# A change to a kernel

A Trainium2 kernel in raw Bass. Each change is traced through the code before it is run; then its result is given, and at the end why.

## The inputs

From the reference program:

~~~python
D_MODEL = 2048
BATCH = 1
SEQ = 128
DEPTH = 1
DEC_BATCH = 1
DEC_SEQ = 128
PAST_LEN = 128
GRID_W = 64
GLA_W = D_MODEL // 2
CONV_W = D_MODEL - GLA_W
GLA_HEADS = 4
DV_HEAD = GLA_W // GLA_HEADS
DK_HEAD = DV_HEAD // 2
GLA_DK = GLA_HEADS * DK_HEAD
GATE_RANK = 16
GATE_TAU = 16.0
CHUNK = 64
CONV_K = 31
N_EXPERTS = 16
N_GROUPS = 4
EXPERTS_PER_GROUP = N_EXPERTS // N_GROUPS
TOP_K = 2
MOE_FF = D_MODEL // 2
EXPERT_BLOCK = 128
DEEPNORM_ALPHA = (2 * DEPTH) ** 0.25
DEEPNORM_BETA = (8 * DEPTH) ** -0.25
EPS = 1e-5
V_START = 2 * GLA_DK
V_END = V_START + GLA_W
SPLIT_POINTS = (GLA_DK, 2 * GLA_DK, V_END, V_END + GLA_W, V_END + GLA_W + GATE_RANK, V_END + GLA_W + 2 * GATE_RANK)
IN_COLS = SPLIT_POINTS[-1] + 2 * CONV_W
kernel_name = 'hybrid_gla_conformer_moe_diffusion_step'
~~~

The reference program's inputs, by name, type and shape:

~~~text
x_prompt: float32 [1, 128, 2048]
x_sample: float32 [1, 128, 2048]
state_gla: float32 [1, 1, 2, 4, 128, 256]
c: float32 [1, 2048]
c_ctx: float32 [2048]
w_mod: float32 [1, 2048, 12288]
b_mod: float32 [1, 12288]
w_in: float32 [1, 2048, 5152]
w_gate_up: float32 [1, 2, 16, 512]
b_gate: float32 [1, 2, 512]
gla_norm_g: float32 [1, 1024]
w_dw: float32 [1, 31, 1024]
b_dw: float32 [1, 1024]
conv_ln_g: float32 [1, 1024]
conv_ln_b: float32 [1, 1024]
w_out: float32 [1, 2048, 2048]
ln1_g: float32 [1, 2048]
ln1_b: float32 [1, 2048]
ln2_g: float32 [1, 2048]
ln2_b: float32 [1, 2048]
w_router: float32 [2048, 16]
b_router: float32 [16]
w_e_gate: float32 [1, 16, 2048, 1024]
w_e_up: float32 [1, 16, 2048, 1024]
w_e_down: float32 [1, 16, 1024, 2048]
~~~

## The kernel

This version passes the check below. Parts that the changes do not touch are left out, as marked.

~~~python
from contextlib import ExitStack
import concourse.bass as bass
from concourse import mybir
ALU = mybir.AluOpType
ACT = mybir.ActivationFunctionType
F32 = mybir.dt.float32
I32 = mybir.dt.int32
U32 = mybir.dt.uint32
AX = mybir.AxisListType
P = 128
G = 2
D = 2048
KT = D // P
BANK = 512
NQ = D // BANK
# ... lines 16 to 23 stand in the diff
RANK = 16
NE, NGRP, PER = 16, 4, 4
FF = 1024
FT = FF // P
# ... lines 28 to 31 left out
SLOTS = 8
UNIT = 2048
# ... lines 34 to 39 left out
U_BANKS = (5, 6, 0, 5)
BACK_BANKS = ((6, 0), (1, 6))
H2T_BANKS = (0, 1, 2, 7)
STEP_UNITS = 24
# ... lines 44 to 56 stand in the diff
                y_prompt, y_sample, new_state):
    with ExitStack() as ctx:
        def sb(name, shape, dt=F32):
            return ctx.enter_context(nc.sbuf_tensor(name, shape, dt))
        def sem(name):
            return ctx.enter_context(nc.semaphore(name))
        ps = [ctx.enter_context(nc.psum_tensor(f"bank{i}", [P, BANK], F32)) for i in range(8)]
        ring = sb("ring", [P, SLOTS, UNIT])
        xres = sb("xres", [P, G, D])
# ... lines 66 to 72 stand in the diff
        gcol = sb("gcol", [P, 3, CC])
        tapT = sb("tapT", [P, CC, 32])
        wr = sb("wr", [P, KT, NE])
        br = sb("br", [P, NE])
        bcol = sb("bcol", [P, 2, NQ, NQ])
        modcol = sb("modcol", [P, 2, NQ, NQ, 2])
        decay = sb("decay", [P, 2, 2, HEADS])
# ... lines 80 to 86 stand in the diff
            for d in dims:
                n *= d
            v = t[:, at:at + n]
            if len(dims) == 2:
                return v.rearrange("p (a b) -> p a b", a=dims[0])
            if len(dims) == 3:
                return v.rearrange("p (a b c) -> p a b c", a=dims[0], b=dims[1])
            return v
# ... lines 95 to 104 left out
        taprow = part(arena, 4096, 1024)
        posb = part(arena, 6144, D)
        rows = arena[0:88, 8192:8192 + P]
        h2 = part(arena, 0, G, D)
# ... lines 109 to 119 stand in the diff
        qTt = part(work, 3072, 2, HEADS, P)
        smid = part(work, 4096, 2, HEADS, DV)
        sig = part(work, 4096, G, 1024)
# ... lines 123 to 125 left out
        modpart = part(work, 0, 2, BANK)
        grelu = part(work, 0, 2, BANK)
        segrow = part(work, 3072, BANK)
# ... lines 129 to 149 stand in the diff
        used = sem("weights_used")
        s_zero = sem("zeroed")
        s_const, s_rows, s_tap, s_wz, s_wgu, s_s0, s_wr, s_bmod, s_ln, s_lnb, s_ln2 = [
            sem(n) for n in ("const_in", "rows_in", "taps_in", "wz_in", "wgu_in", "s0_in", "router_in",
                             "bmod_in", "ln1_in", "ln1_bcast_in", "ln2_bcast_in")]
        s_x = [sem("x_prompt_in"), sem("x_sample_in")]
        silu_c = sem("cond_silu")
        rows_ps, tap_ps, cond_rdy, tap_rdy, xpos = [sem(n) for n in (
            "rows_ps", "tap_ps", "cond_ready", "tap_ready", "pos_added")]
        xT_ps, xT_ev, part_ev, col_ps, bcol_rdy, col_rdy, h_dve, h_act = [sem(n) for n in (
            "xT_ps", "xT_evacuated", "modpart_evacuated", "modcol_ps", "bcol_ready", "modcol_ready",
            "h1_prompt", "h1_sample")]
        seg_out, seg_add, seg_dve = [sem(n) for n in ("seg_out", "seg_added", "seg_evacuated")]
        z_ps, z_ev, gate_ps, gate_out, gate_rdy = [sem(n) for n in (
            "z_ps", "z_evacuated", "gate_ps", "gate_out", "gate_ready")]
        ev = [sem(f"pass{i}_evacuated") for i in range(PASSES_IN)]
        uT_ps, uT_ev, conv_c, back_ps, back_var, back_sd, back_ev = [sem(n) for n in (
            "uT_ps", "uT_evacuated", "conv_chain", "conv_back_ps", "conv_var", "conv_sd", "conv_normed")]
        a_ps, a_exp, a_rdy, at_ps, at_ev, kv_ps, kv_ev, kv2_ps, o_ps, o_sq, o_rdy = [sem(n) for n in (
            "decays_ps", "decays_exp", "qk_decayed", "attn_ps", "attn_masked", "kv_ps", "state_mid", "kv2_ps",
            "o_ps", "o_rms", "o_ready")]
        fin_rdy, state_out = sem("final_state_ready"), sem("state_out")
        yT_ps, yT_ev, cT_ps, cT_ev = [sem(n) for n in ("yT_ps", "yT_evacuated", "cT_ps", "cT_evacuated")]
        g1_in, mod2_in, row2 = [sem(n) for n in ("g1_broadcast", "ln1_mod_broadcast", "ln1_mod_rows")]
        m_ev, ln_v, ln_s, xn_rdy, h2_rdy, h2T_ps, h2T_v, h2T_s, lg_ps = [sem(n) for n in (
            "m_evacuated", "ln1_var", "ln1_sd", "x_normed", "h2_ready", "h2T_ps", "h2T_dve", "h2T_act", "logits_ps")]
# ... lines 176 to 189 stand in the diff
        def pass_bank(p, i):
            return (4 * p + i) % 7
        def pass_end(p):
# ... lines 193 to 219 stand in the diff
            n = 0
            def unit(dst, src):
                nonlocal n
                if n >= SLOTS:
                    sp.wait_ge(used, n - SLOTS + 1)
                sp.dma_start(dst, src).then_inc(slot[n % SLOTS], 16)
# ... lines 226 to 252 left out
            def expert(t, e):
                for i in range(STEP_UNITS):
                    sl = i % SLOTS
                    r = i // 2
                    if i < 16:
                        w = w_e_gate if i % 2 == 0 else w_e_up
                        src = w[0, e, r * 256:(r + 1) * 256, :].rearrange("(i p) n -> p i n", i=2)
                        dst = ring[:, sl, :].rearrange("p (i n) -> p i n", i=2)
                    else:
                        src = w_e_down[0, e, (i - 16) * P:(i - 15) * P, :]
                        dst = ring[:, sl, :]
                    sp.wait_ge(used, t * STEP_UNITS + (PRE_UNITS + i - SLOTS + 1))
                    sp.dma_start(dst, src).then_inc(slot[sl], 16)
# ... lines 266 to 269 left out
            with sp.Fori(0, MAX_EXTRA) as j:
                go = sp.value_load(steps[0:1, 3, bass.ds(j + NE, 1)], min_val=0, max_val=1)
# ... lines 272 to 275 left out
        def _(pool):
# ... lines 277 to 283 left out
            def add_segment(s):
                pool.wait_ge(seg_out, s - 1)
                nc.gpsimd.tensor_tensor(modrow[:, s - 2, :], modrow[:, s - 2, :], segrow, ALU.add).then_inc(seg_add, 1)
            gates(1)
            pool.wait_ge(s_bmod, 32)
            add_segment(2)
            gates(0)
# ... lines 291 to 301 stand in the diff
                nc.gpsimd.tensor_tensor(xres[:, g, :], xres[:, g, :], lng, ALU.mult).then_inc(pch, 1)
            for g in range(G):
                pool.wait_ge(pch, g + 1)
                nc.gpsimd.tensor_tensor(xres[:, g, :], xres[:, g, :], lnb, ALU.add).then_inc(x1_rdy, 1)
# ... lines 306 to 319 stand in the diff
            pool.wait_ge(t_gain, 1)
            nc.gpsimd.tensor_tensor(acc[:, 0, :], acc[:, 0, :], lnb, ALU.add).then_inc(t_out[0], 1)
        @block.scalar
        def _(act):
            n = 0
            def link(ins):
                nonlocal n
# ... lines 327 to 333 stand in the diff
            act.dma_start(rows[32:40, :], r128(gla_norm_g[0])).then_inc(s_rows, 16)
            act.dma_start(rows[40:48, :], r128(conv_ln_g[0])).then_inc(s_rows, 16)
            act.dma_start(rows[48:56, :], r128(conv_ln_b[0])).then_inc(s_rows, 16)
            act.dma_start(rows[56:88, :], r128(b_mod[0, 0:2 * D])).then_inc(s_rows, 16)
            act.dma_start(taprow[0:TAPS, :], w_dw[0]).then_inc(s_tap, 16)
            act.dma_start(taprow[TAPS:TAPS + 1, :], b_dw).then_inc(s_tap, 16)
            act.dma_start(xres[:, 0, :], x_prompt[0]).then_inc(s_x[0], 16)
            act.dma_start(xres[:, 1, :], x_sample[0]).then_inc(s_x[1], 16)
# ... lines 342 to 344 left out
            for g in range(G):
                act.dma_start(modrow[g:97 + g:32, :, :], mod_rows[:, 2:6, :]).then_inc(s_bmod, 16)
            for i, w in enumerate((ln1_g, ln1_b)):
                for g in range(G):
                    act.dma_start(lnrow[g:97 + g:32, i, :], w[0].rearrange("(q j) -> q j", q=NQ)).then_inc(s_ln, 16)
# ... lines 350 to 373 left out
            def gates(g, banks):
                if g == 0:
                    act.wait_ge(gate_rdy, 2)
                for d in range(2):
                    dst = gg[:, g, d, :]
# ... lines 379 to 432 left out
            def broadcast(dst, place, signal):
                for g in range(G):
                    for q in range(NQ):
                        r = 32 * q + g
                        act.dma_start(dst[:, g, q * BANK:(q + 1) * BANK],
                                      modrow[r:r + 1, place, :].unsqueeze(1).broadcast_to([1, P, BANK])).then_inc(signal, 16)
# ... lines 439 to 454 left out
            act.wait_ge(h2_rdy, 2)
            act.dma_start(lng, ln1_g[0].partition_broadcast(P)).then_inc(s_lnb, 16)
            act.dma_start(lnb, ln1_b[0].partition_broadcast(P)).then_inc(s_lnb, 16)
            act.wait_ge(lmax, 1)
# ... lines 459 to 504 stand in the diff
                                     bias=small[:, 63:64]).then_inc(t_sd, 1)
            act.wait_ge(t_out[0], 1)
            act.dma_start(y_prompt[0], acc[:, 0, :]).then_inc(out_s, 16)
            for i in range(2):
                cs = slice(i * D // 2, (i + 1) * D // 2)
                act.wait_ge(t_out[1], i + 1)
                act.dma_start(y_sample[0, :, cs], acc[:, 1, cs]).then_inc(out_s, 16)
            act.wait_ge(out_s, 48)
        @block.tensor
        def _(pe):
            n = 0
            mm = nc.tensor.matmul
            tr = nc.tensor.transpose
            def arrive():
                pe.wait_ge(slot[n % SLOTS], 16 * (n // SLOTS + 1))
            pe.wait_ge(s_const, 16)
            pe.wait_ge(s_rows, 96)
            pe.wait_ge(silu_c, 1)
            tr(ps[6][:, 0:88], rows[:, :], ident[0:88, 0:88]).then_inc(rows_ps, 1)
# ... lines 524 to 558 left out
            def wide_pass(bank, us=range(PASS_UNITS), before=None, after=None):
                nonlocal n
                for u in us:
                    arrive()
                    for i in range(2):
                        kt = 2 * u + i
                        for k in range(4):
                            if before and kt == 0:
                                before(k)
                            g, hf = divmod(k, 2)
# ... lines 569 to 578 left out
            for b in range(8):
# ... lines 580 to 584 left out
                for i in range(4):
                    kt = 4 * (b % 4) + i
# ... lines 587 to 746 left out
            for i in range(G * 8):
                g, kt = divmod(i, 8)
# ... lines 749 to 756 left out
            for g in range(G):
                pe.wait_ge(h2_rdy, g + 1)
                for b in range(4):
                    if g:
                        pe.wait_ge((h2T_v, h2T_s)[b % 2], b // 2 + 1)
                    for i in range(4):
                        kt = 4 * b + i
# ... lines 764 to 773 left out
                last.then_inc(lg_ps, 1)
# ... lines 775 to 779 left out
            mm(ps[5][:, NE:2 * NE], ones, s_g[0], start=False, stop=True)
            mm(ps[5][:, 32:48], ones, s_g[0], start=True, stop=False)
            last = mm(ps[5][:, 32:48], ones, s_g[1], start=False, stop=True)
# ... lines 783 to 883 stand in the diff
            v = nc.vector
            def link(ins):
                nonlocal n
                n += 1
                ins.then_inc(dch, 1)
                dve.wait_ge(dch, n)
# ... lines 890 to 917 left out
            for qb in range(NQ):
# ... lines 919 to 924 left out
                for j in range(NQ):
                    kt = NQ * qb + j
# ... lines 927 to 930 left out
            for i in range(4):
                g, hf = divmod(i, 2)
                dve.wait_ge(ev[0], i + 1)
                cs = slice(hf * BANK, (hf + 1) * BANK)
# ... lines 935 to 942 left out
            for c0 in range(0, CC, 2):
                for k in range(TAPS):
                    for cc in (c0, c0 + 1):
                        src = uT[:, cc, :, k:k + P]
# ... lines 947 to 1030 left out
            for p in range(2):
                dve.wait_ge(used, PRE_UNITS - SEG_UNITS + (p - 1) * PASS_UNITS)
                for g in range(G):
                    for hf in range(2):
                        q = 2 * p + hf
                        cs = slice(q * BANK, (q + 1) * BANK)
                        ins = v.tensor_tensor(g1b[:, g, cs], ps[4 * p + 2 * g + hf][:, :], g1b[:, g, cs], ALU.mult)
                        ins.then_inc(m_ev, 1)
                        dve.wait_ge(m_ev, 4 * p + 2 * g + hf + 1)
                        link(v.scalar_tensor_tensor(xres[:, g, cs], xres[:, g, cs], ALPHA, g1b[:, g, cs], ALU.mult, ALU.add))
                        v.bn_stats(stats[:, g, q, :], xres[:, g, cs]).then_inc(dch, 1)
# ... lines 1042 to 1045 left out
            for g in range(G):
# ... lines 1047 to 1052 left out
                v.scalar_tensor_tensor(h2[:, g, :], h2[:, g, :], small[:, 42 + g:43 + g], B2b[:, g, :],
                                       ALU.mult, ALU.add).then_inc(h2_rdy, 1)
                for b in range(2):
                    dve.wait_ge(h2T_ps, 4 * g + 2 * b + 1)
                    v.tensor_copy(hT[:, 8 * b:8 * b + 4, g * P:(g + 1) * P],
                                  ps[H2T_BANKS[2 * b]][:, :].rearrange("p (k t) -> p k t", k=4)).then_inc(h2T_v, 1)
# ... lines 1059 to 1065 stand in the diff
            f3 = lambda i: rt[:, i, 0:32].rearrange("p (a b) -> p a b", b=PER)
            f8 = lambda i: rt[:, 13, 8 * i:8 * i + 8]
            b4 = lambda a: a.unsqueeze(2).broadcast_to([P, a.shape[1], PER])
            bN = lambda a: a.unsqueeze(2).broadcast_to([P, G, NE])
            g16 = lambda i: rt[:, i, 0:32].rearrange("p (g e) -> p g e", g=G)
            dve.wait_ge(s_wr, 32)
            dve.wait_ge(lg_ps, 2)
# ... lines 1073 to 1102 left out
            link(v.tensor_scalar(f(7), f(7), -1.0, None, ALU.add))
            ex = lambda i: extra[:, i, :].rearrange("p (j e) -> p j e", j=MAX_EXTRA)
            exs = lambda i: extra[:, i, 0:MAX_EXTRA]
            jn = lambda a: a.unsqueeze(1).broadcast_to([P, MAX_EXTRA, NE])
# ... lines 1107 to 1116 stand in the diff
                    link(v.tensor_copy(rt[:, b, 0:sh], rt[:, a, 0:sh]))
                    link(v.tensor_tensor(rt[:, b, sh:width], rt[:, a, sh:width], rt[:, a, 0:width - sh], ALU.add))
# ... lines 1119 to 1224 stand in the diff
                    dve.wait_ge(t_sd, 1)
                    link(v.reciprocal(small[:, 42:43], small[:, 40:41]))
                    v.tensor_scalar(acc[:, 0, :], acc[:, 0, :], small[:, 36:37], small[:, 42:43],
                                    ALU.subtract, ALU.mult).then_inc(t_nrm, 1)
            dve.wait_ge(s_ln2, 32)
            dve.wait_ge(t_sd, 2)
            link(v.reciprocal(small[:, 43:44], small[:, 41:42]))
            for i in range(2):
                cs = slice(i * D // 2, (i + 1) * D // 2)
# ... lines 1234 to 1240 left out
def _constants():
# ... lines 1242 to 1246 left out
    t[:, C_INCF:C_INCF + P] = np.where(same & (s <= m), -1 / TAU, 0.0)
    t[:, C_RESTF:C_RESTF + P] = np.where(same & (s > m), -1 / TAU, 0.0)
    t[:, C_INCB:C_INCB + P] = np.where(same & (s >= m), -1 / TAU, 0.0)
# ... lines 1250 to 1265 stand in the diff
    pr = (tok // 64).astype(np.float32)[:, None] * omega
    pc = (tok % 64).astype(np.float32)[:, None] * omega
    pos = np.concatenate([np.sin(pr), np.cos(pr), np.sin(pc), np.cos(pc)], axis=-1).astype(np.float32)
    return t, pos
def kernel(**inputs):
# ... lines 1271 to 1276 left out
    table, pos = _constants()
# ... lines 1278 to 1287 left out
~~~

## The check

Each version is built for the chip and then run in the instruction-level simulator with its race detector on. The run must end, and the outputs must be finite and agree with the reference within bounds. A version can fail by a data race, a semaphore race, a deadlock, NaN or inf, wrong values, a read of memory that it has not written, or a refusal by the build. The simulator fills memory that was never written with NaN and refuses most reads of bytes that still belong to an earlier tile. The race detector takes semaphore waits and drains, with what follows from them, as order. Queue order serves between TensorE's matmuls and transposes, except in the row-tile case below; on another engine it does not order a compute instruction's write after an earlier compute instruction's read, whatever the distance. It also counts as data races, when nothing orders them, two engines on one PSUM bank and 32-partition quadrant, reads included; two matmuls from different row tiles of one tiling mode into one bank and quadrant; and two Pool instructions in which different Q7 cores both read or both write the same 16 partitions, the cores being counted from each operand's start partition. A wait on an engine's compute instruction covers its earlier compute instructions. Most reads of SBUF or PSUM bytes last written under another tensor's name are refused, padding included.

## Change 1, to the kernel above

~~~diff
--- before.py
+++ after.py
@@ -16,8 +16,7 @@
 HEADS, DK, DV = 4, 128, 256
 HALF = 64
 CAP = 128
-BLK = 32
-NBLK = CAP // BLK
+ONE, TWO = 32, 64
 CONV_W = 1024
 CC = CONV_W // P
 TAPS, PAD = 31, 15
@@ -44,13 +43,15 @@
 PRE_UNITS = 6 * SEG_UNITS + (PASSES_IN + 2) * PASS_UNITS
 MAX_EXTRA = G * P * 2 // (CAP + 1)
 NSTEP = NE + MAX_EXTRA
-C_ID, C_INCF, C_RESTF, C_INCB, C_RESTB, C_BEFORE, C_ONES, C_IOTA, C_SEL = [P * i for i in range(9)]
+C_ID, C_INCF, C_RESTF, C_INCB, C_RESTB, C_BEFORE, C_ONES, C_SEL = [P * i for i in range(8)]
 C_SUM = C_SEL + 8 * P
 C_KEY = C_SUM + 2
 C_J = C_KEY + 32
 C_EXP = C_J + 16 * MAX_EXTRA
-C_OFF = C_EXP + NSTEP + 1
-C_END = C_OFF + NSTEP + 1
+C_E = C_EXP + NSTEP + 1
+C_FOLD = C_E + NE
+C_TAB = C_FOLD + 64
+C_END = C_TAB + 4 * P
 def hybrid_step(nc, x_prompt, x_sample, state_gla, c, c_ctx, w_mod, b_mod, w_in, w_gate_up, b_gate,
                 gla_norm_g, w_dw, b_dw, conv_ln_g, conv_ln_b, w_out, ln1_g, ln1_b, ln2_g, ln2_b,
                 w_router, b_router, w_e_gate, w_e_up, w_e_down, table, pos,
@@ -66,7 +67,7 @@
         hT = sb("hT", [P, KT, G * P])
         arena = sb("arena", [P, 5 * 2048])
         work = sb("work", [P, 10720])
-        const = sb("const", [P, C_END])
+        const = sb("const", [P, C_TAB])
         modrow = sb("modrow", [P, 4, BANK])
         lnrow = sb("lnrow", [P, 2, BANK])
         condT = sb("condT", [P, KT, 32])
@@ -80,7 +81,7 @@
         small = sb("small", [P, 64])
         stats = sb("stats", [P, G, NQ, 6])
         rt = sb("rt", [P, 14, 32])
-        extra = sb("extra", [P, 10, NE * MAX_EXTRA])
+        extra = sb("extra", [P, 4, NE * MAX_EXTRA])
         steps = sb("steps", [P, 5, NSTEP + 1], I32)
         def part(t, at, *dims):
             n = 1
@@ -109,11 +110,7 @@
         acc = part(arena, 4096, G, D)
         g2b = part(arena, 0, G, D)
         g1b = part(arena, 4096, G, D)
-        wsel = part(arena, 8192, G, CAP)
-        wselT = part(arena, 8448, G, P)
-        hTm = part(arena, 8704, NBLK, 2, P)
-        hTf = part(arena, 8704, FT, P)
-        wselN = part(arena, 9728, G, P)
+        yf = part(arena, 8192, D)
         kTt = part(work, 0, 2, HEADS, P)
         kdec = part(work, 1024, 2, BANK)
         attnT = part(work, 2048, 2, HEADS, P)
@@ -129,21 +126,24 @@
         G2b = part(work, 0, G, D)
         B2b = part(work, 4096, G, D)
         XT = part(work, 0, KT, CAP)
-        ye = part(work, 2048, NBLK, BANK)
-        hs = part(work, 8704, 2, 256)
-        hh = part(work, 9216, 2, 256)
-        hs1, hh1 = part(work, 8704, BANK), part(work, 9216, BANK)
-        sel = part(work, 9728, G, CAP)
-        yf = part(hT[:, :, :].rearrange("p k t -> p (k t)"), 0, D)
+        hs = part(work, 2048, 2, BANK)
+        hh = part(work, 3072, 2, BANK)
         lng = part(work, 4096, D)
         lnb = part(work, 6144, D)
         junk = part(work, 8192, BANK)
+        hT8 = part(work, 8192, FT, P)
+        hTs = part(work, 8192, 4, 2 * ONE)
+        places = part(work, 9216, 4 * P)
+        sel = part(work, 9728, G, CAP)
+        wsel = part(work, 9984, G, CAP)
+        wselT = part(work, 10240, G, P)
         ident = const[:, C_ID:C_ID + P]
         incl = [const[:, C_INCF:C_INCF + P], const[:, C_INCB:C_INCB + P]]
         rest = [const[:, C_RESTF:C_RESTF + P], const[:, C_RESTB:C_RESTB + P]]
         before = const[:, C_BEFORE:C_BEFORE + P]
         ones = const[:, C_ONES:C_ONES + P]
-        iota = const[:, C_IOTA:C_IOTA + P]
+        experts = const[:, C_E:C_E + NE]
+        fold = const[:, C_FOLD:C_FOLD + 64]
         pick = lambda g, q: const[:, C_SEL + (2 * q + g) * P:C_SEL + (2 * q + g + 1) * P]
         key4 = const[:, C_KEY:C_KEY + 32]
         slot = [sem(f"slot{i}") for i in range(SLOTS)]
@@ -176,14 +176,13 @@
         lmax, lexp, sel_rdy, rk_ps, tab_rdy = [sem(n) for n in (
             "logit_max", "logit_exp", "selected", "rank_ps", "steps_ready")]
         dch, ach = sem("dve_chain"), sem("act_chain")
-        st_onehot, st_sel, st_gath, st_wTp, st_wN, st_wT, st_xv = [sem(n) for n in (
-            "step_onehot", "step_weights", "step_gather_ps", "step_wT_ps", "step_wN", "step_wT", "step_x")]
-        st_cmb, st_add = sem("step_combine_ps"), sem("step_added")
-        bk_hs, bk_h, bk_hTp, bk_hT, bk_y, bk_yf = [sem(n) for n in (
-            "block_silu", "block_h", "block_hT_ps", "block_hT", "block_y", "block_y_by_slot")]
-        x1_rdy, added, g2_ps, g2_ev, t_g2f, t_base, t_mul, t_var, t_sd, t_nrm, t_gain, out_s = [sem(n) for n in (
-            "x1_ready", "all_but_last_step_added", "g2_ps", "g2_evacuated", "tail_g2_f", "tail_base",
-            "tail_last_g2_f", "tail_var", "tail_sd", "tail_normed", "tail_gained", "out_done")]
+        st_sel, st_gath, st_wTp, st_wN, st_xv, st_cmb, st_add = [sem(n) for n in (
+            "step_selected", "step_gather_ps", "step_wT_ps", "step_wT", "step_x", "step_combine_ps", "step_added")]
+        bk_a, bk_v, bk_hTp, bk_hT, bk_y = [sem(n) for n in (
+            "block_gate", "block_up", "block_hT_ps", "block_hT", "block_y")]
+        s_tab = sem("places_in")
+        x1_rdy, added, g2_ps, g2_ev, t_var, t_sd, t_nrm, t_gain, out_s = [sem(n) for n in (
+            "x1_ready", "all_steps_added", "g2_ps", "g2_evacuated", "tail_var", "tail_sd", "tail_normed", "tail_gained", "out_done")]
         t_out = [sem("y_prompt_ready"), sem("y_sample_ready")]
         pch = sem("pool_chain")
         wmod2, win2, wout2 = w_mod[0], w_in[0], w_out[0]
@@ -193,27 +192,20 @@
             return 2 * SEG_UNITS + PASS_UNITS + 2 * PASS_UNITS * p - (1 if p else 0)
         def seg_slice(q):
             return slice(32 * q, 32 * q + 32)
-        def for_steps(eng, expert, blocks, full):
-            def step(t):
-                nb = eng.value_load(steps[0:1, 1, bass.ds(t, 1)], min_val=1, max_val=NBLK)
-                b0 = eng.value_load(steps[0:1, 2, bass.ds(t, 1)], min_val=0, max_val=NBLK * NSTEP)
-                expert(t, b0)
-                for v in range(1, NBLK + 1):
-                    with eng.If(nb == v):
-                        if v < NBLK:
-                            blocks(t, b0, v)
-                        else:
-                            full(t, b0)
+        def for_steps(eng, head, one, two, four):
             eng.wait_ge(tab_rdy, 1)
-            with eng.Fori(0, NE) as e:
-                step(e)
-            eng.wait_ge(tab_rdy, 2)
-            total = eng.value_load(steps[0:1, 4, 0:1], min_val=NE, max_val=NSTEP)
-            with eng.If(total > NE):
-                with eng.Fori(0, MAX_EXTRA) as j:
-                    go = eng.value_load(steps[0:1, 3, bass.ds(j + NE, 1)], min_val=0, max_val=1)
-                    with eng.If(go > 0):
-                        step(j + NE)
+            with nc.Fori(0, NSTEP, 1, engines=bass.OrderedEngineSet([eng.engine]), head_slot={eng.engine: 0}) as t:
+                go = eng.value_load(steps[0:1, 3, bass.ds(t, 1)], min_val=0, max_val=1)
+                with eng.If(go > 0):
+                    size = eng.value_load(steps[0:1, 1, bass.ds(t, 1)], min_val=1, max_val=3)
+                    head(t)
+                    with eng.If(size < 2):
+                        one(t)
+                    with eng.If(size == 2):
+                        two(t)
+                    with eng.If(size > 2):
+                        four(t)
+                    eng.wait_ge(tab_rdy, 2)
         block = ctx.enter_context(nc.Block())
         @block.sync
         def _(sp):
@@ -291,11 +283,6 @@
             add_segment(3)
             pool.wait_ge(ln_v, 2)
             nc.gpsimd.memset(acc, 0.0).then_inc(st_add, 8)
-            nc.gpsimd.memset(wselT, 0.0).then_inc(st_wT, 1)
-            pool.wait_ge(h2_rdy, 2)
-            nc.gpsimd.memset(ye, 0.0).then_inc(bk_y, 1)
-            pool.wait_ge(lg_ps, 2)
-            nc.gpsimd.memset(yf, 0.0).then_inc(bk_yf, 64)
             pool.wait_ge(xn_rdy, 2)
             pool.wait_ge(s_lnb, 32)
             for g in range(G):
@@ -306,14 +293,6 @@
             for g in range(G):
                 pool.wait_ge(x1_rdy, g + 1)
                 nc.gpsimd.tensor_scalar(xres[:, g, :], xres[:, g, :], ALPHA, None, ALU.mult).then_inc(pch, 1)
-            pool.wait_ge(added, 1)
-            for q in range(NQ):
-                cs = slice(q * BANK, (q + 1) * BANK)
-                pool.wait_ge(g2_ev, NQ + q + 1)
-                nc.gpsimd.tensor_tensor(acc[:, 1, cs], acc[:, 1, cs], g2b[:, 1, cs], ALU.mult).then_inc(t_g2f, 1)
-                pool.wait_ge(t_g2f, q + 1)
-                pool.wait_ge(pch, 2 * G)
-                nc.gpsimd.tensor_tensor(acc[:, 1, cs], acc[:, 1, cs], xres[:, 1, cs], ALU.add).then_inc(t_base, 1)
             pool.wait_ge(s_ln2, 32)
             pool.wait_ge(t_nrm, 1)
             nc.gpsimd.tensor_tensor(acc[:, 0, :], acc[:, 0, :], lng, ALU.mult).then_inc(t_gain, 1)
@@ -327,7 +306,7 @@
                 n += 1
                 ins.then_inc(ach, 1)
                 act.wait_ge(ach, n)
-            act.dma_start(const[:, :], table).then_inc(s_const, 16)
+            act.dma_start(const[:, :], table[:, 0:C_TAB]).then_inc(s_const, 16)
             r128 = lambda a: a.rearrange("(k p) -> k p", p=P)
             act.dma_start(rows[0:16, :], r128(c_ctx)).then_inc(s_rows, 16)
             act.dma_start(rows[16:32, :], r128(c[0])).then_inc(s_rows, 16)
@@ -459,46 +438,41 @@
             for g in range(G):
                 nc.scalar.activation(rt[:, 1, g * NE:(g + 1) * NE], rt[:, 0, g * NE:(g + 1) * NE], ACT.Exp,
                                      bias=small[:, 44 + g:45 + g], accum_out=small[:, 48 + g:49 + g]).then_inc(lexp, 1)
-            def expert(t, b0):
+            def head(t):
                 pass
-            def blocks(t, b0, v):
+            def up_done(t):
                 act.wait_ge(used, t * STEP_UNITS + (PRE_UNITS + 16))
-                for b in range(v):
-                    if b >= 2:
-                        act.wait_ge(bk_h, b0 + (b - 1))
-                    nc.scalar.activation(hs[:, b % 2, :], ps[b][:, 0:256], ACT.Silu).then_inc(bk_hs, 1)
-                act.wait_ge(st_cmb, t * 8 + 8)
-                act.wait_ge(st_wN, t + 1)
-                nc.scalar.copy(wselT, wselN).then_inc(st_wT, 1)
+            def down_done(t):
                 act.wait_ge(used, t * STEP_UNITS + (PRE_UNITS + 24))
-                act.wait_ge(bk_yf, b0 * 64 + 64)
-                for b in range(v):
-                    nc.scalar.copy(ye[:, b, :], ps[4 + b][:, :]).then_inc(bk_y, 1)
-                    act.wait_ge(bk_y, b0 + (b + 2))
-                    for q in range(4):
-                        act.dma_start(yf[seg_slice(b), q * BANK:(q + 1) * BANK],
-                                      ye[seg_slice(q), b, :]).then_inc(bk_yf, 16)
-            def full(t, b0):
-                act.wait_ge(used, t * STEP_UNITS + (PRE_UNITS + 16))
+            def one(t):
+                up_done(t)
+                nc.scalar.copy(hs[:, 0, :], ps[0][:, :]).then_inc(bk_a, 1)
+                act.wait_ge(bk_hTp, t * 2 + 1)
+                nc.scalar.activation(hs[:, 1, 0:256], ps[4][:, 0:256], ACT.Silu).then_inc(bk_a, 1)
+                down_done(t)
+                nc.scalar.copy(yf[:, 0:BANK], ps[6][:, :]).then_inc(bk_y, 4)
+            def two(t):
+                up_done(t)
+                nc.scalar.activation(hs[:, 0, :], ps[0][:, :], ACT.Silu).then_inc(bk_a, 2)
+                down_done(t)
+                nc.scalar.copy(yf[:, 0:BANK], ps[5][:, :]).then_inc(bk_y, 2)
+            def four(t):
+                up_done(t)
                 for hf in range(2):
-                    if hf:
-                        act.wait_ge(bk_h, b0 + 2)
-                    nc.scalar.activation(hs1, ps[hf][:, :], ACT.Silu).then_inc(bk_hs, 2)
-                act.wait_ge(st_cmb, t * 8 + 8)
-                act.wait_ge(st_wN, t + 1)
-                nc.scalar.copy(wselT, wselN).then_inc(st_wT, 1)
-                act.wait_ge(used, t * STEP_UNITS + (PRE_UNITS + 24))
+                    nc.scalar.activation(hs[:, hf, :], ps[hf][:, :], ACT.Silu).then_inc(bk_a, 1)
+                down_done(t)
                 for q in range(2):
-                    nc.scalar.copy(yf[:, q * BANK:(q + 1) * BANK], ps[4 + q][:, :]).then_inc(bk_y, 2)
-            for_steps(act, expert, blocks, full)
+                    nc.scalar.copy(yf[:, q * BANK:(q + 1) * BANK], ps[4 + q][:, :]).then_inc(bk_y, 1)
+            act.wait_ge(yT_ev, 4)
+            act.dma_start(places, table[:, C_TAB:C_END]).then_inc(s_tab, 16)
+            for_steps(act, head, one, two, four)
+            act.wait_ge(x1_rdy, 2)
+            act.dma_start(lng, ln2_g[0].partition_broadcast(P)).then_inc(s_ln2, 16)
+            act.dma_start(lnb, ln2_b[0].partition_broadcast(P)).then_inc(s_ln2, 16)
             for j in range(G * NQ):
                 g, q = divmod(j, NQ)
-                if j == NQ:
-                    act.wait_ge(x1_rdy, 2)
-                    act.dma_start(lng, ln2_g[0].partition_broadcast(P)).then_inc(s_ln2, 16)
-                    act.dma_start(lnb, ln2_b[0].partition_broadcast(P)).then_inc(s_ln2, 16)
                 act.wait_ge(g2_ps, j + 1)
-                nc.scalar.copy(g2b[:, g, q * BANK:(q + 1) * BANK], ps[4 + j % 2][:, :]).then_inc(g2_ev, 1)
+                nc.scalar.copy(g2b[:, g, q * BANK:(q + 1) * BANK], ps[j][:, :]).then_inc(g2_ev, 1)
             for g in range(G):
                 act.wait_ge(t_var, g + 1)
                 nc.scalar.activation(small[:, 40 + g:41 + g], small[:, 37 + 2 * g:38 + 2 * g], ACT.Sqrt,
@@ -783,101 +757,89 @@
             last.then_inc(rk_ps, 1)
             def unit_in(t, i):
                 pe.wait_ge(slot[i % SLOTS], t * 48 + 16 * (PRE_UNITS // SLOTS + i // SLOTS + 1))
-            def expert(t, b0):
-                pe.wait_ge(st_onehot, t * 2 + 2)
-                pe.wait_ge(st_add, t * 8 + 8)
+            def head(t):
+                pe.wait_ge(st_sel, t + 1)
                 for kt in range(KT):
+                    if kt % 4 == 0:
+                        pe.wait_ge(st_add, t * 8 + (kt // 4 + 1))
                     for g in range(G):
                         last = mm(ps[kt // 4][:, (kt % 4) * P:(kt % 4 + 1) * P],
                                   h2[:, g, kt * P:(kt + 1) * P], sel[:, g, :], start=(g == 0), stop=(g == 1))
                     if kt % 4 == 3:
                         last.then_inc(st_gath, 1)
-                pe.wait_ge(st_sel, t + 1)
-                pe.wait_ge(bk_y, b0 + 1)
+                pe.wait_ge(st_add, t * 8 + 8)
                 for g in range(G):
                     last = tr(ps[4][:, g * P:(g + 1) * P], wsel[:, g, :], ident)
                 last.then_inc(st_wTp, 1)
                 pe.wait_ge(st_xv, t * 4 + 4)
-                pe.wait_ge(st_wN, t + 1)
-            def combine_one(j):
-                g, q = divmod(j, NQ)
-                mm(ps[q][:, :], wselT[:, g, :], yf[:, q * BANK:(q + 1) * BANK], start=True, stop=True).then_inc(st_cmb, 1)
-            def combine(t, b0):
-                pe.wait_ge(bk_yf, b0 * 64 + 64)
-                pe.wait_ge(bk_y, b0 + 1)
-                pe.wait_ge(st_wT, t + 1)
-                for j in range(G * NQ):
-                    if j >= NQ:
-                        pe.wait_ge(st_add, t * 8 + (j + 5))
-                    combine_one(j)
-            def blocks(t, b0, v):
-                for i in range(16):
-                    unit_in(t, i)
-                    for k in range(2):
-                        kt = 2 * (i // 2) + k
-                        for b in range(v):
-                            for q in range(4):
-                                last = mm(ps[b][seg_slice(q), (i % 2) * 256:(i % 2 + 1) * 256], XT[:, kt, b * BLK:(b + 1) * BLK],
-                                          ring[:, i % SLOTS, k * 1024 + q * 256:k * 1024 + (q + 1) * 256],
-                                          start=(i == 0 and k == 0), stop=(kt == KT - 1), skip_group_check=True)
-                    last.then_inc(used, 1)
-                for b in range(v):
-                    pe.wait_ge(bk_h, b0 + (b + 1))
-                    for j in range(2):
-                        last = tr(ps[4 + b][:, j * P:(j + 1) * P], hh[:, b % 2, j * P:(j + 1) * P], ident)
-                    last.then_inc(bk_hTp, 1)
-                combine(t, b0)
-                pe.wait_ge(bk_hT, b0 + v)
-                for i in range(FT):
-                    unit_in(t, 16 + i)
-                    for b in range(v):
-                        lhsT = hTm[:, b, i % 2, BLK * (i // 2):BLK * (i // 2 + 1)]
-                        for q in range(4):
-                            last = mm(ps[4 + b][seg_slice(q), :], lhsT, ring[:, i, q * BANK:(q + 1) * BANK],
-                                      start=(i == 0), stop=(i == FT - 1))
-                    last.then_inc(used, 1)
-            def full(t, b0):
+            def up(t, rows, place):
                 for i in range(16):
                     unit_in(t, i)
                     for k in range(2):
                         kt = 2 * (i // 2) + k
                         for hf in range(2):
-                            last = mm(ps[2 * (i % 2) + hf][:, :], XT[:, kt, :],
+                            bank, at, chains = place(i % 2, k, hf)
+                            last = mm(ps[bank][at:at + rows, :], XT[:, kt, 0:rows],
                                       ring[:, i % SLOTS, k * 1024 + hf * BANK:k * 1024 + (hf + 1) * BANK],
-                                      start=(kt == 0), stop=(kt == KT - 1))
+                                      start=(i < 2 and k < chains), stop=(i >= 14 and k >= 2 - chains))
                     last.then_inc(used, 1)
-                for hf in range(2):
-                    pe.wait_ge(bk_h, b0 + (2 * hf + 2))
-                    for j in range(4):
-                        last = tr(ps[4 + hf][:, j * P:(j + 1) * P], hh1[:, j * P:(j + 1) * P], ident)
-                    last.then_inc(bk_hTp, 2)
-                combine(t, b0)
-                pe.wait_ge(bk_hT, b0 + 4)
+            def down(t, rows, weights, place):
+                pe.wait_ge(bk_hT, t * 2 + 2)
                 for i in range(FT):
                     unit_in(t, 16 + i)
                     for q in range(NQ):
-                        last = mm(ps[4 + q][:, :], hTf[:, i, :], ring[:, i, q * BANK:(q + 1) * BANK],
+                        bank, at = place(q)
+                        last = mm(ps[bank][at:at + rows, :], weights(i), ring[:, (16 + i) % SLOTS, q * BANK:(q + 1) * BANK],
                                   start=(i == 0), stop=(i == FT - 1))
                     last.then_inc(used, 1)
+                pe.wait_ge(bk_y, t * 4 + 4)
+            def one(t):
+                up(t, ONE, lambda s, k, hf: (s, 64 * k + 32 * hf, 2))
+                pe.wait_ge(st_wN, t + 1)
+                pe.wait_ge(bk_a, t * 2 + 1)
+                for c in range(4):
+                    last = mm(ps[4][:, c * 64:(c + 1) * 64], hs[:, 0, c * P:(c + 1) * P], fold, start=True, stop=True)
+                last.then_inc(bk_hTp, 1)
+                pe.wait_ge(bk_v, t * 2 + 2)
+                for c in range(4):
+                    last = mm(ps[5][:, c * 64:(c + 1) * 64], hh[:, 0, c * P:(c + 1) * P], fold, start=True, stop=True)
+                last.then_inc(bk_hTp, 1)
+                down(t, ONE, lambda i: hTs[:, i % 4, ONE * (i // 4):ONE * (i // 4 + 1)], lambda q: (6, ONE * q))
+                for j in range(G * NQ):
+                    g, q = divmod(j, NQ)
+                    r = slice(ONE * q, ONE * q + ONE)
+                    mm(ps[j][:, :], wselT[r, g, :], yf[r, 0:BANK], start=True, stop=True).then_inc(st_cmb, 1)
+            def two(t):
+                up(t, TWO, lambda s, k, hf: (s, 64 * hf, 1))
+                pe.wait_ge(st_wN, t + 1)
+                pe.wait_ge(bk_v, t * 2 + 2)
+                for c in range(4):
+                    last = tr(ps[4][:, c * P:(c + 1) * P], hh[:, 0, c * P:(c + 1) * P], ident)
+                last.then_inc(bk_hTp, 2)
+                down(t, TWO, lambda i: hT8[:, i % 4, TWO * (i // 4):TWO * (i // 4 + 1)], lambda q: (5 + q // 2, TWO * (q % 2)))
+                for j in range(G * NQ):
+                    g, q = divmod(j, NQ)
+                    r = slice(TWO * (q % 2), TWO * (q % 2) + TWO)
+                    mm(ps[j][:, :], wselT[r, g, :], yf[r, (q // 2) * BANK:(q // 2 + 1) * BANK],
+                       start=True, stop=True).then_inc(st_cmb, 1)
+            def four(t):
+                up(t, P, lambda s, k, hf: (2 * s + hf, 0, 1))
+                pe.wait_ge(st_wN, t + 1)
+                for hf in range(2):
+                    pe.wait_ge(bk_v, t * 2 + hf + 1)
+                    for c in range(4):
+                        last = tr(ps[4 + hf][:, c * P:(c + 1) * P], hh[:, hf, c * P:(c + 1) * P], ident)
+                    last.then_inc(bk_hTp, 1)
+                down(t, P, lambda i: hT8[:, i, :], lambda q: (4 + q, 0))
+                for j in range(G * NQ):
+                    g, q = divmod(j, NQ)
+                    mm(ps[j][:, :], wselT[:, g, :], yf[:, q * BANK:(q + 1) * BANK], start=True, stop=True).then_inc(st_cmb, 1)
             pe.wait_ge(seg_dve, 2)
-            for_steps(pe, expert, blocks, full)
-            tl = pe.value_load(steps[0:1, 4, 0:1], min_val=NE, max_val=NSTEP)
-            bl = pe.value_load(steps[0:1, 4, 1:2], min_val=NE, max_val=NBLK * NSTEP)
-            pe.wait_ge(bk_y, bl + 1)
-            for g in range(G):
-                for q in range(NQ):
-                    j = NQ * g + q
-                    if j >= 2:
-                        pe.wait_ge(g2_ev, j - 1)
-                    mm(ps[4 + j % 2][:, :], pick(g, q), modrow[:, 3, :], start=True, stop=True).then_inc(g2_ps, 1)
-                if g == 0:
-                    pe.wait_ge(st_add, tl * 8 + 8)
-                    pe.wait_ge(bk_yf, bl * 64 + 64)
-                    pe.wait_ge(st_wT, tl + 1)
-                for q in range(NQ):
-                    if g:
-                        pe.wait_ge(t_mul, q + 1)
-                    combine_one(NQ * g + q)
+            for_steps(pe, head, one, two, four)
+            pe.wait_ge(added, 1)
+            for j in range(G * NQ):
+                g, q = divmod(j, NQ)
+                mm(ps[j][:, :], pick(g, q), modrow[:, 3, :], start=True, stop=True).then_inc(g2_ps, 1)
         @block.vector
         def _(dve):
             n = 0
@@ -1059,7 +1021,8 @@
             for g in range(G):
                 v.tensor_scalar(xres[:, g, :], xres[:, g, :], small[:, 36 + 2 * g:37 + 2 * g],
                                 small[:, 42 + g:43 + g], ALU.subtract, ALU.mult).then_inc(xn_rdy, 1)
-            link(v.memset(steps[:, 2, 0:1], 0))
+            link(v.memset(steps[:, 1, :], 3))
+            link(v.memset(steps[:, 2, :], 3 * P))
             link(v.memset(steps[:, 3, 0:NE], 1))
             link(v.tensor_copy(steps[:, 0, :], const[:, C_EXP:C_EXP + NSTEP + 1]))
             f = lambda i: rt[:, i, 0:32]
@@ -1107,10 +1070,6 @@
             jrow = const[:, C_J:C_J + NE * MAX_EXTRA].rearrange("p (j e) -> p j e", j=MAX_EXTRA)
             cnt, ov = rt[:, 9, 0:NE], rt[:, 9, NE:2 * NE]
             link(v.tensor_copy(cnt, ps[5][:, 32:48]))
-            def block_count(dst, src, base):
-                link(v.tensor_scalar(dst, src, base + BLK + 0.5, 1.0, ALU.is_gt, ALU.add))
-                for k in range(2, NBLK):
-                    link(v.scalar_tensor_tensor(dst, src, base + k * BLK + 0.5, dst, ALU.is_gt, ALU.add))
             def prefix(a, b, width):
                 sh = 1
                 while sh < width:
@@ -1119,106 +1078,86 @@
                     a, b, sh = b, a, 2 * sh
                 return a
             by_step = lambda a: a.rearrange("p (g e) -> p e g", g=NGRP)
-            block_count(rt[:, 10, 0:NE].rearrange("p (e g) -> p e g", g=NGRP), by_step(cnt), 0.0)
-            link(v.tensor_copy(steps[:, 1, 0:NE], rt[:, 10, 0:NE]))
-            v.tensor_copy(steps[:, 2, 1:NE + 1], rt[:, prefix(10, 11, NE), 0:NE]).then_inc(tab_rdy, 1)
+            over = rt[:, 10, 0:NE].rearrange("p (e g) -> p e g", g=NGRP)
+            link(v.tensor_scalar(over, by_step(cnt), ONE + 0.5, None, ALU.is_gt))
+            link(v.scalar_tensor_tensor(over, by_step(cnt), TWO + 0.5, over, ALU.is_gt, ALU.add))
+            link(v.tensor_scalar(steps[:, 1, 0:NE], rt[:, 10, 0:NE], 1.0, None, ALU.add))
+            v.tensor_scalar(steps[:, 2, 0:NE], rt[:, 10, 0:NE], float(P), None, ALU.mult).then_inc(tab_rdy, 1)
             def extra_steps():
                 link(v.tensor_scalar(ov, cnt, CAP + 0.5, None, ALU.is_gt))
                 link(v.tensor_copy(rt[:, 11, 0:NE], ov))
                 cum = rt[:, prefix(11, 12, NE), 0:NE]
                 link(v.tensor_tensor(ex(0), jn(cum), jrow, ALU.is_le))
                 link(v.tensor_reduce(exs(1), ex(0), AX.X, ALU.add))
-                link(v.tensor_tensor(ex(2), jn(iota[:, 0:NE]), exs(1).unsqueeze(2).broadcast_to([P, MAX_EXTRA, NE]),
-                                     ALU.is_equal))
-                link(v.tensor_tensor(ex(2), ex(2), jn(cnt), ALU.mult))
-                link(v.tensor_reduce(exs(3), ex(2), AX.X, ALU.add))
-                link(v.memset(rt[:, 10, :], 0.0))
-                link(v.tensor_copy(rt[:, 10, 0:NE], steps[:, 1, 0:NE]))
-                block_count(rt[:, 10, NE:NSTEP], exs(3), float(CAP))
-                link(v.tensor_copy(steps[:, 1, NE:NSTEP], rt[:, 10, NE:NSTEP]))
-                link(v.tensor_copy(exs(7), rt[:, 10, NE:NSTEP]))
-                blocks_to = rt[:, prefix(10, 11, NSTEP), 0:NSTEP]
-                link(v.tensor_copy(steps[:, 2, NE + 1:NSTEP + 1], blocks_to[:, NE:NSTEP]))
                 link(v.tensor_scalar(steps[:, 0, NE:NSTEP], exs(1), NE - 1.0, None, ALU.min))
-                link(v.tensor_scalar(steps[:, 3, NE:NSTEP], exs(1), NE - 0.5, None, ALU.is_lt))
-                link(v.tensor_scalar(exs(5), exs(1), NE - 0.5, None, ALU.is_lt))
-                link(v.tensor_reduce(extra[:, 6, 0:1], exs(5), AX.X, ALU.add))
-                link(v.tensor_scalar(steps[:, 4, 0:1], extra[:, 6, 0:1], float(NE), None, ALU.add))
-                link(v.tensor_tensor(exs(5), exs(5), exs(7), ALU.mult))
-                link(v.tensor_reduce(extra[:, 6, 1:2], exs(5), AX.X, ALU.add))
-                v.tensor_tensor(steps[:, 4, 1:2], extra[:, 6, 1:2], blocks_to[:, NE - 1:NE], ALU.add).then_inc(tab_rdy, 1)
-                dve.wait_ge(tab_rdy, 2)
-            def select(t, e):
+                v.tensor_scalar(steps[:, 3, NE:NSTEP], exs(1), NE - 0.5, None, ALU.is_lt).then_inc(tab_rdy, 1)
+            def select(t, e, place):
                 for g in range(G):
-                    v.tensor_scalar(sel[:, g, :], iota, const[:, bass.ds(t + C_OFF, 1)],
-                                    rt[:, 7, bass.ds(e + g * NE, 1)], ALU.add, ALU.is_equal).then_inc(st_onehot, 1)
-                dve.wait_ge(st_onehot, t * 2 + 2)
+                    v.tensor_scalar(sel[:, g, :], place, rt[:, 7, bass.ds(e + g * NE, 1)], None, ALU.is_equal)
                 for g in range(G):
-                    last = v.tensor_scalar(wsel[:, g, :], sel[:, g, :], rt[:, 5, bass.ds(e + g * NE, 1)], None, ALU.mult)
+                    last = v.tensor_scalar(wsel[:, g, :], place, rt[:, 7, bass.ds(e + g * NE, 1)],
+                                           rt[:, 5, bass.ds(e + g * NE, 1)], ALU.is_equal, ALU.mult)
                 last.then_inc(st_sel, 1)
-            def expert(t, b0):
+            def select_next(t):
+                e = dve.value_load(steps[0:1, 0, bass.ds(t, 1)], min_val=0, max_val=NE - 1)
+                at = dve.value_load(steps[0:1, 2, bass.ds(t, 1)], min_val=0, max_val=3 * P)
+                select(t, e, places[:, bass.ds(at, P)])
+            def head(t):
                 for i in range(4):
                     dve.wait_ge(st_gath, t * 4 + (i + 1))
                     v.tensor_copy(XT[:, 4 * i:4 * i + 4, :],
                                   ps[i][:, :].rearrange("p (k s) -> p k s", k=4)).then_inc(st_xv, 1)
                 dve.wait_ge(st_wTp, t + 1)
-                dve.wait_ge(st_wT, t + 1)
-                v.tensor_copy(wselN, ps[4][:, 0:256].rearrange("p (g t) -> p g t", g=G)).then_inc(st_wN, 1)
-                nxt = dve.value_load(steps[0:1, 0, bass.ds(t + 1, 1)], min_val=0, max_val=NE - 1)
-                select(t + 1, nxt)
-            def blocks(t, b0, nb):
-                for b in range(nb):
-                    dve.wait_ge(bk_hs, b0 + (b + 1))
-                    if b >= 2:
-                        dve.wait_ge(bk_hTp, b0 + (b - 1))
-                    v.tensor_tensor(hh[:, b % 2, :], hs[:, b % 2, :], ps[b][:, 256:512], ALU.mult).then_inc(bk_h, 1)
-                    if b >= 1:
-                        hT_out(b0, b - 1)
-                hT_out(b0, nb - 1)
-                add(t)
-            def full(t, b0):
-                for hf in range(2):
-                    dve.wait_ge(bk_hs, b0 + (2 * hf + 2))
-                    if hf:
-                        dve.wait_ge(bk_hTp, b0 + 2)
-                    v.tensor_tensor(hh1, hs1, ps[2 + hf][:, :], ALU.mult).then_inc(bk_h, 2)
-                    dve.wait_ge(bk_hTp, b0 + (2 * hf + 2))
-                    v.tensor_copy(hTf[:, 4 * hf:4 * hf + 4, :],
-                                  ps[4 + hf][:, :].rearrange("p (j t) -> p j t", j=4)).then_inc(bk_hT, 2)
-                add(t)
-                dve.wait_ge(used, t * STEP_UNITS + (PRE_UNITS + 24))
-                for q in range(2, 4):
-                    v.tensor_copy(yf[:, q * BANK:(q + 1) * BANK], ps[4 + q][:, :]).then_inc(bk_yf, 128)
+                v.tensor_copy(wselT, ps[4][:, 0:256].rearrange("p (g t) -> p g t", g=G)).then_inc(st_wN, 1)
+                select_next(t + 1)
             def add(t):
                 for j in range(8):
                     g, q = divmod(j, 4)
                     cs = slice(q * BANK, (q + 1) * BANK)
                     dve.wait_ge(st_cmb, t * 8 + (j + 1))
-                    v.tensor_tensor(acc[:, g, cs], ps[q][:, :], acc[:, g, cs], ALU.add).then_inc(st_add, 1)
-            def hT_out(b0, b):
-                dve.wait_ge(bk_hTp, b0 + (b + 1))
-                v.tensor_copy(hTm[:, b], ps[4 + b][:, 0:256].rearrange("p (j t) -> p j t", j=2)).then_inc(bk_hT, 1)
-            select(0, 0)
+                    v.tensor_tensor(acc[:, g, cs], ps[j][:, :], acc[:, g, cs], ALU.add).then_inc(st_add, 1)
+            def one(t):
+                dve.wait_ge(used, t * STEP_UNITS + (PRE_UNITS + 16))
+                v.tensor_copy(hh[:, 0, :], ps[1][:, :]).then_inc(bk_v, 2)
+                dve.wait_ge(bk_hTp, t * 2 + 2)
+                dve.wait_ge(bk_a, t * 2 + 2)
+                v.tensor_tensor(hTs, hs[:, 1, 0:256].rearrange("p (c s) -> p c s", c=4),
+                                ps[5][:, 0:256].rearrange("p (c s) -> p c s", c=4), ALU.mult).then_inc(bk_hT, 2)
+                add(t)
+            def two(t):
+                dve.wait_ge(bk_a, t * 2 + 2)
+                v.tensor_tensor(hh[:, 0, :], hs[:, 0, :], ps[1][:, :], ALU.mult).then_inc(bk_v, 2)
+                dve.wait_ge(bk_hTp, t * 2 + 2)
+                v.tensor_copy(hT8[:, 0:4, :], ps[4][:, :].rearrange("p (c s) -> p c s", c=4)).then_inc(bk_hT, 2)
+                dve.wait_ge(used, t * STEP_UNITS + (PRE_UNITS + 24))
+                v.tensor_copy(yf[:, BANK:2 * BANK], ps[6][:, :]).then_inc(bk_y, 2)
+                add(t)
+            def four(t):
+                for hf in range(2):
+                    dve.wait_ge(bk_a, t * 2 + hf + 1)
+                    v.tensor_tensor(hh[:, hf, :], hs[:, hf, :], ps[2 + hf][:, :], ALU.mult).then_inc(bk_v, 1)
+                for hf in range(2):
+                    dve.wait_ge(bk_hTp, t * 2 + hf + 1)
+                    v.tensor_copy(hT8[:, 4 * hf:4 * hf + 4, :],
+                                  ps[4 + hf][:, :].rearrange("p (c s) -> p c s", c=4)).then_inc(bk_hT, 1)
+                dve.wait_ge(used, t * STEP_UNITS + (PRE_UNITS + 24))
+                for q in range(2, 4):
+                    v.tensor_copy(yf[:, q * BANK:(q + 1) * BANK], ps[4 + q][:, :]).then_inc(bk_y, 1)
+                add(t)
+            dve.wait_ge(s_tab, 16)
+            dve.wait_ge(tab_rdy, 1)
+            select_next(0)
             extra_steps()
-            for_steps(dve, expert, blocks, full)
+            for_steps(dve, head, one, two, four)
             v.memset(small[:, 62:63], 0.0).then_inc(added, 1)
-            for q in range(NQ):
-                cs = slice(q * BANK, (q + 1) * BANK)
-                dve.wait_ge(g2_ev, q + 1)
-                link(v.tensor_tensor(acc[:, 0, cs], acc[:, 0, cs], g2b[:, 0, cs], ALU.mult))
-                dve.wait_ge(pch, 2 * G)
-                link(v.tensor_tensor(acc[:, 0, cs], acc[:, 0, cs], xres[:, 0, cs], ALU.add))
-            tl = dve.value_load(steps[0:1, 4, 0:1], min_val=NE, max_val=NSTEP)
+            dve.wait_ge(pch, 2 * G)
             for g in range(G):
                 for q in range(NQ):
                     j = NQ * g + q
                     cs = slice(q * BANK, (q + 1) * BANK)
-                    if g:
-                        dve.wait_ge(t_base, q + 1)
-                    dve.wait_ge(st_cmb, tl * 8 + (j + 1))
-                    v.tensor_tensor(g2b[:, g, cs], ps[q][:, :], g2b[:, g, cs], ALU.mult).then_inc(t_mul, 1)
-                    dve.wait_ge(t_mul, j + 1)
-                    link(v.tensor_tensor(acc[:, g, cs], g2b[:, g, cs], acc[:, g, cs], ALU.add))
+                    dve.wait_ge(g2_ev, j + 1)
+                    link(v.tensor_tensor(acc[:, g, cs], acc[:, g, cs], g2b[:, g, cs], ALU.mult))
+                    link(v.tensor_tensor(acc[:, g, cs], acc[:, g, cs], xres[:, g, cs], ALU.add))
                     link(v.bn_stats(stats[:, g, q, :], acc[:, g, cs]))
                 v.bn_aggr(small[:, 36 + 2 * g:38 + 2 * g], stats[:, g, :, :]).then_inc(t_var, 1)
                 if g == 0:
@@ -1250,16 +1189,18 @@
     t[:, C_RESTB:C_RESTB + P] = np.where(same & (s < m), -1 / TAU, 0.0)
     t[:, C_BEFORE:C_BEFORE + P] = s < m
     t[:, C_ONES:C_ONES + P] = 1.0
-    t[:, C_IOTA:C_IOTA + P] = m
+    for i, (size, off) in enumerate(((ONE, 0), (TWO, 0), (CAP, 0), (CAP, CAP))):
+        t[:, C_TAB + i * P:C_TAB + (i + 1) * P] = m % size + off
+    t[:, C_E:C_E + NE] = np.arange(NE)
+    t[:, C_FOLD:C_FOLD + 64] = s % 64 == np.arange(64)[None, :]
     for q in range(NQ):
         for g in range(G):
             t[32 * q + g, C_SEL + (2 * q + g) * P:C_SEL + (2 * q + g + 1) * P] = 1.0
             t[32 * q + g, C_SUM + g] = 1.0
     t[:, C_KEY:C_KEY + 32] = np.tile([4, 3, 2, 1], 8)
     t[:, C_J:C_J + NE * MAX_EXTRA] = np.repeat(np.arange(MAX_EXTRA), NE)
-    t[:, C_EXP:C_OFF] = NE - 1
+    t[:, C_EXP:C_E] = NE - 1
     t[:, C_EXP:C_EXP + NE] = np.arange(NE).reshape(NGRP, PER).T.reshape(-1)
-    t[:, C_OFF:C_END] = CAP * (np.arange(NSTEP + 1) >= NE)
     nf = D // 4
     omega = np.float32(1.0) / np.power(np.float32(10000.0), np.arange(nf, dtype=np.float32) / np.float32(nf))
     tok = np.arange(P)
~~~

### Trace

1. The diff, in order.
- Constants: BLK/NBLK become ONE=32 and TWO=64; C_IOTA and C_OFF go; C_E, C_FOLD and C_TAB come in. `const` is now C_TAB wide.
- Buffers: `extra` shrinks to 4 rows. `yf` moves to arena 8192. hs, hh, hT8, hTs, places, wsel and wselT are placed in `work`.
- Semaphores: the step set is renamed, and `s_tab` is added.
- for_steps: one loop over NSTEP with head/one/two/four.
- Pool: four memsets and the last-step tail go.
- ACT: new evacuations, the `places` DMA, and a g2 copy from ps[j].
- PE: new head, up, down and combine; the tail waits on `added`.
- DVE: a size table, a shorter extra_steps, new select and step bodies, and a plain tail.
- Host table: new columns.

2. Space. In `work`, XT is 0..2048, hs 2048..3072, hh 3072..4096, lng 4096..6144, lnb 6144..8192, hT8 8192..9216, places 9216..9728, sel 9728..9984, wsel 9984..10240 and wselT 10240..10496, below 10720. hTs lies inside hT8, and a step uses only one of them. `yf` is 8192..10240 of arena's 10240; acc ends at 8192 and h2 at 4096. const and extra shrink.

3. Step table. MAX_EXTRA = 512//129 = 3, so NSTEP = 19 and row indices run 0..19. Row 1 is memset to 3 and row 2 to 384; `over` then gives 0/1/2, so row 1 is 1/2/3 and row 2 is 0/128/256 for t<16. The `tab_rdy` increment sits on the last of these, after linked writes. Row 3 for t<16 is memset to 1. Could an engine read row 3 at t=16 before extra_steps writes it? Step 0 always goes and ends with `eng.wait_ge(tab_rdy, 2)`, whose increment is on that write. select_next(19) reads row 0 index 19 (copied from C_EXP) and row 2 = 384, and `places[384:512]` is in bounds. Row 4 is no longer written. SP's printed extra loop reads row 3, and its four unprinted lines cannot be checked.

4. `places`. ACT issues the DMA after h2_rdy 2, lmax and yT_ev 4; DVE does `dve.wait_ge(s_tab, 16)` before select_next(0). The bytes are written under `work` before the first read. Whatever stood at 9216 earlier is partly unprinted, but the waits in front of the DMA are late in the program.

5. Slot geometry, size 1. `up` uses bank i%2 at partition 64k+32hf, and start is true for i<2 with both k, so each quadrant starts once. The Trainium skill's PSUM page says `first_mm` clears the bank only in the quadrants written, so the four chains do not clear each other. All 128 partitions are filled before ACT copies ps[0] and DVE copies ps[1]. Fold adds rows m and m+64, with m = 32hf+tok, giving column 64c+32hf+tok. Feature block i = 4hf+c, and `hTs[:, i % 4, ONE * (i // 4)...]` reads exactly that. `down` writes bank 6 at 32q. Combine row 32q+slot needs wselT to repeat every 32 slots, and the table column m%32 does that.

6. Size 2: gate in bank 0, up in bank 1, at 64hf; start only at k=0 and stop at i>=14, k=1. The transpose gives column 64hf+tok and the down read matches. Down goes to banks 5 and 6 at 64(q%2); yf holds q//2 as a column block; combine agrees. Size 3: banks 0..3, hT8 filled per half, down in banks 4..7. Extras use offset 128, covering ranks 128..255. Unselected ranks are -1 and match no place.

7. Step counters. bk_a, bk_v, bk_hTp and bk_hT each gain 2 per step in all three sizes. bk_y gains 4: ACT 4; ACT 2 and DVE 2; or 1+1 and 1+1. Can a wait on bk_y be met by the wrong increments? PE waits for the full t*4+4 and no step t+1 increment can precede PE's passing it. st_add starts at 8 from Pool. For t=1, gather bank i waits 9+i, which is add j=i of step 0, the read of that bank. ps[4] waits 16.

8. PSUM. PE waits st_xv 4t+4 before `up` overwrites the gathered banks, and st_wN before ps[4] is rewritten. In size 1, ACT reads ps[4] while PE writes ps[5]: separate banks. `down` into bank 6 follows bk_hT; in size 3, banks 4 and 5 have been evacuated by then. Combine writes one matmul per bank j. Do the row tiles at 32q collide? For j=0..7 the banks are 0..7, each hit once, and every earlier write there has an engine read and a wait in between (bk_a, bk_v, bk_hT, bk_y, or st_add of the previous step). st_cmb counts matmuls from different row tiles; the TensorE page says MATMULs complete in program order, so count j+1 means matmul j.

9. WAR on SBUF. DVE rewrites sel and wsel after st_wTp t+1, which follows PE's gather and transposes. wselT is rewritten after that same wait, later in PE's queue than the step t-1 combine. hs and yf are rewritten by ACT after `used` of step t, past the step t-1 reads. DVE's earlier read of hs[:,1] went through bk_hT into PE before `used`. hh and hT8 follow likewise.

10. Deadlock. In size 1 PE waits bk_a 2t+1 (ACT's copy, needing only `used`), then signals bk_hTp; ACT's Silu and DVE's product follow. DVE finishes extra_steps before its loop, so tab_rdy 2 always arrives. No circle.

11. Removed Pool memsets. The initial credits on bk_y, bk_yf and st_wT went together with the waits that counted them. Each size writes every yf byte it then reads.

12. Tail. `added` follows all DVE adds, so PE may overwrite all eight banks, and g2b may overwrite h2 because gathers are finished. The ln2 DMA into lng and lnb waits x1_rdy 2, Pool's last use. DVE waits pch 4 (two gain multiplies, two ALPHA multiplies) and g2_ev j+1, which also orders acc's last adds through PE. ACT copies all eight before waiting t_var, and PE issues all eight unconditionally.

13. Operands. The product hTs takes one PSUM input. Pool touches no PSUM. `s % 64 == np.arange(64)[None, :]` needs s to be a column; its definition is left out. The keyword form of `nc.Fori` cannot be checked from printed lines.

14. Weighing. No failure was found. The riskiest new access is the row-tiled combine into eight banks; one bank per matmul with the bk_y, bk_hT and st_add waits closes it. What remains is the loop form and unprinted lines. The forecast is a pass.

Verdict before the run: it passes the check (chance of passing: 80 in 100).

### Result

The version passed the check.

## Why change 1 passed

A near version failed with a data race:

~~~text
RaceCondition: Single-core race (core 0)
READ(steps) without proper synchronization with prior op WRITE(steps) which is DVE instruction #447, but this READ is only synchronized with DVE instructions through #446.
Prior Instruction I-3990 : DVE TensorScalarPtr wait:S[dve_chain]>=75 out=[dt.int32@steps_set+40:[[100, 128], [1, 16]]] in=[dt.float32@rt_set+320:[[448, 128], [1, 16]], 128] op0=AluOpType.mult reverse0=False op1=AluOpType.bypass reverse1=False apply_transpose=False is_tensor_scalar_addr=False is_scalar_tensor_tensor=False is_tensor_tensor_scan=False negate_second_output=False  update:S[steps_ready]++1
[cut]
~~~

From that version to this one:

~~~diff
--- before.py
+++ after.py
@@ -779,8 +779,8 @@
                         kt = 2 * (i // 2) + k
                         for hf in range(2):
-                            bank, at, first = place(i % 2, k, hf)
+                            bank, at, chains = place(i % 2, k, hf)
                             last = mm(ps[bank][at:at + rows, :], XT[:, kt, 0:rows],
                                       ring[:, i % SLOTS, k * 1024 + hf * BANK:k * 1024 + (hf + 1) * BANK],
-                                      start=(i < 2 and first), stop=(i >= 14 and k == 1))
+                                      start=(i < 2 and k < chains), stop=(i >= 14 and k >= 2 - chains))
                     last.then_inc(used, 1)
             def down(t, rows, weights, place):
@@ -795,5 +795,5 @@
                 pe.wait_ge(bk_y, t * 4 + 4)
             def one(t):
-                up(t, ONE, lambda s, k, hf: (s, 64 * k + 32 * hf, True))
+                up(t, ONE, lambda s, k, hf: (s, 64 * k + 32 * hf, 2))
                 pe.wait_ge(st_wN, t + 1)
                 pe.wait_ge(bk_a, t * 2 + 1)
@@ -811,5 +811,5 @@
                     mm(ps[j][:, :], wselT[r, g, :], yf[r, 0:BANK], start=True, stop=True).then_inc(st_cmb, 1)
             def two(t):
-                up(t, TWO, lambda s, k, hf: (s, 64 * hf, k == 0))
+                up(t, TWO, lambda s, k, hf: (s, 64 * hf, 1))
                 pe.wait_ge(st_wN, t + 1)
                 pe.wait_ge(bk_v, t * 2 + 2)
@@ -824,5 +824,5 @@
                        start=True, stop=True).then_inc(st_cmb, 1)
             def four(t):
-                up(t, P, lambda s, k, hf: (2 * s + hf, 0, k == 0))
+                up(t, P, lambda s, k, hf: (2 * s + hf, 0, 1))
                 pe.wait_ge(st_wN, t + 1)
                 for hf in range(2):
@@ -1146,4 +1146,5 @@
                 add(t)
             dve.wait_ge(s_tab, 16)
+            dve.wait_ge(tab_rdy, 1)
             select_next(0)
             extra_steps()
~~~

The weakest place is DVE's first table read. The last write of the table before that read, `v.tensor_scalar(steps[:, 2, 0:NE], rt[:, 10, 0:NE], float(P), None, ALU.mult).then_inc(tab_rdy, 1)`, is not passed through `link`, so DVE does not wait for it there. `select_next(0)` then does `dve.value_load(steps[0:1, 2, bass.ds(t, 1)], ...)`, before `for_steps` gives DVE its own wait. In this version `dve.wait_ge(tab_rdy, 1)` stands between the two.

The near version lacks that line. Its message names the write: output `steps_set+40`, which is row 2 of 20 columns, 16 wide, with `update:S[steps_ready]++1`. The read was ordered only through #446, one short of #447. The message does not print the reader; likely it is that `value_load`. The `s_tab` wait covers the `places` DMA, not this write.

The rule comes from the check: waits and drains count as order. The VectorE page agrees that the DRAIN does not make a same-engine read-after-write safe.

The other differing lines set matmul flags. Worked out by hand, only size 1's k=0 chains change, by gaining `stop`; the message does not concern them.

On a chip the load could return the earlier memset's 384 (not run).

The trace in hindsight. The forecast was right, but no step closed the place where the near version broke. Step 3 put the first `tab_rdy` increment on the last write before `extra_steps` and asked only about row 3; step 4 quoted `dve.wait_ge(s_tab, 16)` and passed over the next line, `dve.wait_ge(tab_rdy, 1)`.

Step 1 is false at "four memsets": Pool loses three, of wselT, ye and yf; that of acc stays.

The pass settles, for the simulator, the row-tiled combine of step 8 and the loop form left open in step 13. Step 6's "Unselected ranks are -1" and part of step 4 rested on left-out lines.

To carry over. When a register load is moved or added on the engine that wrote the table, check that a wait or an explicit drain of this engine stands between the last write of the entries it loads and the load, above all where that write signals another semaphore instead of the engine's chain.
